# A change to a kernel

A Trainium2 kernel in raw Bass. Each change is traced through the code before it is run; then its result is given, and at the end why.

## The inputs

From the reference program:

~~~python
D_MODEL = 1024
BATCH = 1
SEQ = 256
DEPTH = 2
N_MIXERS = 2
RET_QK_DIM = 256
RET_HEADS = D_MODEL // RET_QK_DIM
RET_V_DIM = 2 * RET_QK_DIM
RET_QK = RET_HEADS * RET_QK_DIM
RET_V = RET_HEADS * RET_V_DIM
RET_CHUNK = 128
ROPE_BASE = 10000.0
DILATED_PAIRS = ((128, 1), (512, 4), (2048, 16))
ATT_GROUPS = 3
ATT_HEAD_DIM = 64
ATT_HEADS = D_MODEL // ATT_HEAD_DIM
ATT_GROUP_W = ATT_HEADS * ATT_HEAD_DIM
BAND_BLOCK = 128
NUM_BUCKETS = 32
MAX_DISTANCE = 2048
D_FF = ((8 * D_MODEL + 3 * 256 - 1) // (3 * 256)) * 256
DEEPNORM_ALPHA = (2 * DEPTH) ** 0.25
DEEPNORM_BETA = (8 * DEPTH) ** -0.25
LN_EPS = 1e-5
GN_EPS = 1e-5
D_MIX = D_MODEL
ATT_HEADS_2 = 8
ATT_HD = 64
D_ATT = ATT_HEADS_2 * ATT_HD
D_CONV = 256
CONV_GROUPS = 4
CONV_K = 31
D_RNN = 256
RNN_BLOCKS = 4
RNN_BD = D_RNN // RNN_BLOCKS
RNN_CONV_K = 4
RG_C = 8.0
Q_BLOCK = 128
EPS = 1e-6
Q0, Q1 = 0, D_ATT
K0, K1 = Q1, Q1 + D_ATT
V0, V1 = K1, K1 + D_ATT
F0, F1 = V1, V1 + ATT_HEADS_2
R0, R1 = C1, C1 + D_RNN
def setup_inputs(seed=0):
    out = dict(first_inputs(seed))
    for name, value in second_inputs(seed + 1).items():
        if name != "x":
            out[name + "_2"] = value
    return out
def setup_inputs(seed=0):
    import zlib
    import numpy as np
    out = dict(_drawn_inputs(seed))
    spreads = {}
    factors = {'rel_bias': 2.99,
     'norm1_g_2': 4.299,
     'conv_dw_b_2': 11.632,
     'conv_ln_g_2': 42.876,
     'conv_ln_b_2': 44.051,
     'rg_conv_b_2': 2.8,
     'rg_b_r_2': 24.07,
     'rg_b_i_2': 8.0,
     'norm2_g_2': 29.693,
     'final_g_2': 35.296}
    for name, (base, spread) in spreads.items():
        noise = np.random.default_rng([zlib.crc32(name.encode()), seed]).standard_normal(out[name].shape)
        drawn = base * np.exp(spread * noise) if base else spread * noise
        out[name] = __import__('jax').numpy.asarray(drawn.astype(out[name].dtype))
    for name, factor in factors.items():
        out[name] = (out[name] * factor).astype(out[name].dtype)
    return out
~~~

## The kernel

This version passes the check below. Parts that the changes do not touch are left out, as marked.

~~~python
from contextlib import ExitStack
import numpy as np
import concourse.bass as bass
from concourse import mybir
F32 = mybir.dt.float32
F32R = mybir.dt.float32r
U32 = mybir.dt.uint32
ACT = mybir.ActivationFunctionType
ALU = mybir.AluOpType
AX = mybir.AxisListType.X
P = 128
T = 256
D = 1024
DB = D // P
TILE = 1024
# ... lines 16 to 22 left out
BUCKETS, MAXD = 32, 2048
# ... lines 24 to 27 left out
NK, TOPK = 128, 16
# ... lines 29 to 35 left out
FFN_TILES = 6 * FU
ATT_TILES = 80
B2_TILES = 21 + 8 + 16 + 128 + 128
U_PICK, U_FREE = 56, 64
U_STEPS = 64
START = {"ret": 0, "ffn0": 64, "att": 64 + FFN_TILES, "ffn1": 64 + FFN_TILES + ATT_TILES}
# ... lines 42 to 47 stand in the diff
B_ORDER = [0, 5, 6, 1, 3, 2, 4] + [9 + j + 4 * m for j in range(4) for m in range(3)] + [7, 8]
PAIR = {"ret": 0, "ffn0": 8, "ffn1": 8 + FU, "b0": 8 + 2 * FU, "b1": 8 + 2 * FU + 64}
C_ID, C_ONE, C_J, C_MASK, C_IOTA, C_I16 = 0, 128, 256, 384, 512, 640
NCONST = 656
R_ROT, R_COS, R_SIN, R_D = 0, 128, 640, 1152
# ... lines 53 to 57 left out
NVEC = 276
def build(nc, stream, x_in, consts, ret_c, att_c, vecs, rg_w, keys, scratch, out):
    with ExitStack() as ctx:
# ... lines 61 to 65 left out
        xT = sb("xT", [DB, T])
        xh, xl = sb("xh", [DB, T], F32R), sb("xl", [DB, T], F32R)
        raw = sb("raw", [4, TILE])
        wh = [sb(f"wh{i}", [DB, P], F32R) for i in range(2)]
        wl = [sb(f"wl{i}", [DB, P], F32R) for i in range(2)]
        mh, ml = sb("mh", [4, T], F32R), sb("ml", [4, T], F32R)
        cst = sb("cst", [NCONST])
        vec = sb("vec", [NVEC])
# ... lines 74 to 79 left out
        ps = ctx.enter_context(nc.psum_tensor("ps", [P, 8, 512], F32))
        ps_a, ps_t, ps_x = ps[:, 0:4, :], ps[:, 4:6, :], ps[:, 6:8, :]
        acc = ps_a.rearrange("p a (b t) -> p (a b) t", b=2)
        def ar(off, *shape):
            n = int(np.prod(shape))
            v = arena[:, off:off + n]
            if len(shape) == 2:
                v = v.rearrange("p (a b) -> p a b", a=shape[0])
            elif len(shape) == 3:
                v = v.rearrange("p (a b c) -> p a b c", a=shape[0], b=shape[1])
            elif len(shape) == 4:
                v = v.rearrange("p (a b c d) -> p a b c d", a=shape[0], b=shape[1], c=shape[2])
            return v
        ident, ones = cst[:, C_ID:C_ID + P], cst[:, C_ONE:C_ONE + P]
        flip, tri = cst[:, C_J:C_J + P], cst[:, C_MASK:C_MASK + P]
# ... lines 95 to 100 stand in the diff
        x_rows = ar(8192, NC_T, D)
        rc = ar(8192, NRET)
        qk, vt, sg = ar(12288, 16, T), ar(16384, NC_T, RH * RV), ar(20480, RVB, T)
        ry, rt = ar(24576, RVB, T), ar(28672, 2, 512)
        sd, rsq = ar(29696, 2, 384), ar(30720, 4, T)
        rstat = ar(10880, 2, 2, T)
        fg, fu, fm = ar(8192, 2, 512), ar(9216, 2, 512), ar(10240, 2, 512)
        aq, ak, av = ar(8192, 24, T), ar(14336, 24, T), ar(20480, NC_T, G3 * D)
        ac = ar(26624, NATT)
        bv = ar(27904, G3, 384)
        bs = ar(2112, 2, G3, T)
        pr = ar(29056, 2, 1152)
        pt_s = ar(31360, 1152)
        ao = ar(0, DB, T)
        ast = ar(2048, 2, 8)
        q2, k2, v2 = ar(8192, 4, T), ar(9216, 4, T), ar(10240, NC_T, 512)
        fz = ar(11264, 6, T)
        ca, cg = ar(12800, 2, T), ar(13312, 2, T)
        cpad, cy = ar(13824, 2, T + 32), ar(14400, 2, T)
        xrp, xc = ar(14912, 2, T + 4), ar(15440, 2, T)
        gg, rr, ri = ar(15952, 2, T), ar(16464, 2, T), ar(16976, 2, T)
        la, aa, th, mu, bt, hs = (ar(17488 + 512 * i, 2, T) for i in range(6))
        csq, cstd = ar(20560, 2, T), ar(21072, 2, T)
        spw = ar(0, 8, 4)
        bd = ar(21632, 2, 2, P)
        p2, p2T, o2 = ar(22144, 2, 384), ar(22912, 384), ar(23296, DB, T)
        st2 = ar(25344, 2, 8)
        pq, pk = ar(8192, 16, T), ar(12288, 2, H2, P)
        sc = ar(28672, NC_T * H2, 2, P)
# ... lines 130 to 147 left out
        hid = ar(0, NK, T)
        o_rows = ar(8192, NC_T, D)
        raw_ready = [sem(f"raw_ready{i}") for i in range(4)]
        w_hi, w_lo, mm_done, evac = sem("w_hi"), sem("w_lo"), sem("mm_done"), sem("evac")
# ... lines 152 to 157 left out
        n_res, n_px, n_mean, n_cen, n_sq, n_psq, n_var, n_std, n_y, n_hi, n_lo = (
            sem(f"norm_{s}") for s in "residual pairs mean centred squares square_pairs variance std scaled "
            "hi lo".split())
# ... lines 161 to 166 left out
        a_s1, a_s, a_b, a_m1, a_m, a_e, a_p, a_t, a_tc, a_o, a_oc, a_hi, a_lo = (
            sem(f"att_{s}") for s in "scores1 scores biased max1 max exp probs turned turned_copied out out_copied hi lo".split())
# ... lines 169 to 185 left out
        NORMS = [("ln", "acc", V_LNG, V_LNB), ("ln", "acc", V_LNG + 8, V_LNB + 8),
# ... lines 187 to 190 left out
        res_before = [4 * sum(s is not None for _, s, _, _ in NORMS[:k]) for k in range(10)]
# ... lines 192 to 194 left out
        def acc_tiles(k):
            return [START["ffn0"], START["att"], START["ffn1"], START["b0"], 0,
                    START["b0"] + 29, START["b1"], START["b1"] + 29, TILES][k]
        @block.sync
        def _(sp):
            def load(slot, g):
                sp.dma_start(raw[:, slot, :], stream[bass.ds(g, 1), :, :].rearrange("a p n -> p (a n)")) \
# ... lines 202 to 224 stand in the diff
            pool.dma_start(vec[:, :], vecs).then_inc(const_in, 16)
            pool.dma_start(x_rows, x_in.rearrange("(c p) d -> p c d", p=P)).then_inc(x_in_s, 16)
            pool.wait_ge(x_turned, 1)
            pool.dma_start(rc, ret_c).then_inc(retc_in, 16)
            pool.wait_ge(n_lo, split_before[1])
# ... lines 230 to 247 left out
        def _(act):
            A = nc.scalar.activation
            steps = [0]
            def link(ins):
                steps[0] = steps[0] + 1
# ... lines 253 to 265 stand in the diff
                n = 0 if i is None else i
                act.wait_ge(mm_done, g + 1 + n * body)
                src = ps_t[0:rows, e % 2, 0:T] if src is None else src
                if back:
                    src = src.rearrange("p (c t) -> p c t", c=NC_T)[:, :, ::-1]
# ... lines 271 to 284 stand in the diff
                        hi(g0 + j + 2, i, 4)
                        evacuate(g0 + j, e0 + j, vT[:, j % 2, :], i=i, body=4)
            def one(ap, n):
                return ap[:, bass.ds(n, 1), :].rearrange("p a b -> p (a b)")
            def pair_hi(src, u, i=None, step=0, tile=0, body=0):
                n = 0 if i is None else i
                if tile:
                    act.wait_ge(mm_done, tile + n * body)
                s = 2 * (u % 2)
                A(mh[:, s:s + 2, :], src, ACT.Copy).then_inc(m_hi, 1)
            def norm(k):
                kind, source, gain, bias = NORMS[k]
                N = D
                if source == "acc":
                    act.wait_ge(mm_done, acc_tiles(k))
                    for h in range(2):
                        A(rows[:, 0, h, :], ps_a[:, 2 * h, :], ACT.Copy).then_inc(row_act, 1)
                for g in range(4):
                    if kind == "ln":
                        act.wait_ge(n_cen, 4 * ln_before[k] + g + 1)
                    elif NORMS[k][1] is not None:
# ... lines 306 to 308 left out
                    A(sq[:, 2 * g:2 * g + 2, :], xT[:, 2 * g:2 * g + 2, :], ACT.Square).then_inc(n_sq, 1)
                A(unused, ones[:, 0:1], ACT.Sqrt)
                act.wait_ge(n_var, k + 1)
                eps = V_EPS1 if kind == "ln" else V_EPS2
                A(std, ps_x[:, 1, 0:T], ACT.Sqrt, bias=vec[:, eps:eps + 1], scale=1.0 / N).then_inc(n_std, 1)
                for g in range(4 if k not in (3, 8) else 0):
# ... lines 315 to 323 stand in the diff
            hi(1)
            act.wait_ge(sp_abs, 1)
            A(spw[:, 2, :], spw[:, 1, :], ACT.Exp, scale=-1.0).then_inc(sp_exp, 1)
            act.wait_ge(x_turned, 1)
            for g in range(4):
                A(xT[:, 2 * g:2 * g + 2, :], acc[:, 2 * g:2 * g + 2, :], ACT.Copy).then_inc(x_copied, 1)
            act.wait_ge(x_copied, 4)
            A(xh[:, :, :], xT[:, :, :], ACT.Copy).then_inc(x_hi, 1)
            run(0, 0, 16, lambda n: one(qk, n))
            values(RET_V, RET_V, 16)
            run(RET_G, RET_G, 16, lambda n: one(sg, n), func=ACT.Silu)
            def ret_copy(h):
                act.wait_ge(r_y, h + 1)
                b0 = 4 * (h % 2)
                A(ry[:, 4 * h:4 * h + 4, :], acc[:, b0:b0 + 4, :], ACT.Copy).then_inc(r_yc, 1)
            ret_copy(0)
            ret_copy(1)
            for h in range(RH):
# ... lines 342 to 346 left out
                A(rstat[:, h % 2, 0, :], ps_t[:, 1, 0:T], ACT.Sqrt, bias=vec[:, V_EPS1:V_EPS1 + 1],
# ... lines 348 to 352 left out
            with act.Fori(0, 3) as i:
                for j in range(4):
                    hi(RET_O + j + 2, i, 4)
# ... lines 356 to 358 left out
            for j in range(12, 16):
                hi(RET_O + j + 2)
            norm(0)
            def ffn(k):
                name = f"ffn{k}"
                g0, e0, u0 = START[name], EV[name], PAIR[name]
                def a_tiles(g, e, u, i=None):
                    for j in range(4):
                        hi(g + j + 2, i, 12)
                        dst = (fg if j < 2 else fu)[:, u % 2, (j % 2) * T:(j % 2 + 1) * T]
                        evacuate(g + j, e + j, dst, ACT.Silu if j < 2 else ACT.Copy, i=i, body=12)
                def pair(u, tile, i=None):
                    n = 0 if i is None else i
# ... lines 372 to 375 left out
                with act.Fori(0, (FU - 1) // 2) as i:
                    A(unused, ones[:, 0:1], ACT.Silu)
                    for v in range(2):
                        b = g0 + 4 + 6 * v
                        a_tiles(b, e0 + 4 + 4 * v, v + 1, i)
                        hi(b + 4 + 2, i, 12)
                        pair(v + 1, b, i)
                        hi(b + 5 + 2, i, 12)
                b = g0 + FFN_TILES - 2
                hi(b + 2)
                hi(b + 3)
            ffn(0)
            norm(1)
            g0, e0 = START["att"], EV["att"]
            run(g0, e0, 8, lambda n: one(aq, n), scale=HD ** -0.5, back=True)
            act.wait_ge(b_vec, 1)
            for g in range(G3):
                A(bv[0:AH, g, :], ps_a[0:AH, g, 0:384], ACT.Copy).then_inc(b_vecc, 1)
            run(g0 + 8, e0 + 8, 16, lambda n: one(aq[:, 8:24, :], n), scale=HD ** -0.5, back=True)
            run(g0 + 24, e0 + 24, 24, lambda n: one(ak, n))
            values(g0 + 48, e0 + 48, 24)
            def exps1(h):
                s = h % 2
                act.wait_ge(a_m1, h + 1)
                A(pr[:, s, 0:768], pr[:, s, 0:768], ACT.Exp, bias=ast[:, s, 2:3],
# ... lines 401 to 407 left out
            def turned(h):
                s = h % 2
                act.wait_ge(a_t, h + 1)
                A(pt_s[:, 1024:1152], ps[:, 3 * s + 2, P:T], ACT.Copy).then_inc(a_tc, 1)
                A(pt_s[:, 0:512], ps[:, 6, :], ACT.Copy).then_inc(a_tc, 1)
                A(pt_s[:, 512:1024], ps[:, 7, :], ACT.Copy).then_inc(a_tc, 1)
            def outs(h):
                s, r = h % 2, 64 * (h % 2)
                act.wait_ge(a_o, h + 1)
                A(ao[r:r + HD, h // 2, :].rearrange("p (c t) -> p c t", c=NC_T),
                  ps[r:r + HD, 3 * s + 2, T:2 * T].rearrange("p (c t) -> p c t", c=NC_T)[:, :, ::-1],
                  ACT.Copy).then_inc(a_oc, 1)
                if s:
                    act.wait_ge(a_oc, h + 1)
                    A(xh[:, h // 2, :], ao[:, h // 2, :], ACT.Copy).then_inc(a_hi, 1)
# ... lines 423 to 435 left out
            for k in range(2):
# ... lines 437 to 446 left out
                def exps2(h):
# ... lines 448 to 451 left out
                    A(p2[:, s, 0:256], ps[:, s, 0:256], ACT.Exp, bias=st2[:, s, 2:3],
                      accum_out=st2[:, s, 4:5]).then_inc(act_step, 1)
                    A(p2[:, s, 256:384], ps[:, s, 256:384], ACT.Exp, bias=st2[:, s, 3:4],
                      accum_out=st2[:, s, 5:6]).then_inc(a_e, 1)
                    steps[0] += 1
                def turned2(h):
                    act.wait_ge(a_t, n0 + h + 1)
                    A(p2T, ps_x[:, 0, 0:384], ACT.Copy).then_inc(a_tc, 1)
                def out2(h):
                    r = 64 * (h % 2)
                    act.wait_ge(a_o, n0 + h + 1)
                    A(o2[r:r + HD, h // 2, :], ps_x[r:r + HD, 1, 0:T], ACT.Copy).then_inc(a_oc, 1)
                def heads_hi(j):
                    act.wait_ge(a_oc, n0 + 2 * j + 2)
                    A((mh[:, 1 + j, :] if j < 3 else xh[:, 3, :]), o2[:, j, :], ACT.Copy).then_inc(a_hi, 1)
                for p, m in enumerate(B_ORDER):
                    hi(g0 + p + 2)
                    dst, func, kw = dsts[m]
                    evacuate(g0 + p, e0 + p, dst, func, **kw)
                    j = (p - 9) // 3
                    if p == 1:
                        A(ident_r, ident, ACT.Copy).then_inc(mask_in, 1)
                        A(tri_r, tri, ACT.Copy).then_inc(mask_in, 1)
                        act.wait_ge(z_abs, k + 1)
                        link(A(fz[0:H2, 2, :], fz[0:H2, 1, :], ACT.Exp, scale=-1.0))
                        A(fz[0:H2, 3, :], fz[0:H2, 2, :], ACT.Ln, bias=ones[0:H2, 0:1]).then_inc(z_ln, 1)
                    elif p == 5:
                        act.wait_ge(rg_mm, k + 1)
                        for b in range(2):
                            c = 2 * k + b
                            A(rr[:, b, :], ps_a[:, 0, b * T:(b + 1) * T], ACT.Sigmoid,
                              bias=vec[:, V_BR + c:V_BR + c + 1]).then_inc(rg_sig, 1)
                            A(ri[:, b, :], ps_a[:, 1, b * T:(b + 1) * T], ACT.Sigmoid,
                              bias=vec[:, V_BI + c:V_BI + c + 1]).then_inc(rg_sig, 1)
# ... lines 486 to 506 left out
                A(xh[:, 6:8, :], o2[:, 6:8, :], ACT.Copy).then_inc(rg_hi, 1)
# ... lines 508 to 510 left out
                A(cstd[:, 0, :], ps_a[:, 3, T:2 * T], ACT.Sqrt, bias=vec[:, V_EPS2:V_EPS2 + 1],
                  scale=1.0 / 256).then_inc(cv_std, 1)
                act.wait_ge(cv_n, k + 1)
                for b in range(2):
                    c = 2 * k + b
                    A(o2[:, 4 + b, :], cy[:, b, :], ACT.Silu, scale=vec[:, V_CG + c:V_CG + c + 1],
                      bias=vec[:, V_CN + c:V_CN + c + 1]).then_inc(cv_o, 1)
                act.wait_ge(cv_o, 2 * k + 2)
                A(xh[:, 4:6, :], o2[:, 4:6, :], ACT.Copy).then_inc(cv_hi, 1)
                run(g0 + 21, e0 + 21, 8, lambda n: one(mix, n))
                norm(5 + 2 * k)
                gu, eu = g0 + 45, e0 + 45
                def keys_scored(j):
                    for c in range(NC_T):
                        act.wait_ge(p_s, 8 * k + 2 * j + c + 1)
                        A(sc[:, 8 * c + 2 * j:8 * c + 2 * j + 2, :, :],
                          ps_a[:, (2 * j + c) % 4, :].rearrange("p (a b c) -> p a b c", a=2, b=2), ACT.Copy) \
                            .then_inc(p_sc, 1)
                for q in range(16):
                    hi(g0 + 29 + q + 2)
# ... lines 531 to 542 stand in the diff
                A(ge, ge, ACT.Exp).then_inc(p_exp, 1)
                for j in range(U_PICK + 1, U_PICK + 4):
                    hi(gu + j + 2)
                    evacuate(gu + j, eu + j, hid[:, j, :], ACT.Gelu_apprx_tanh)
                act.wait_ge(p_t, k + 1)
                for c in range(NC_T):
                    A(pickT[:, 0:3, c * P:(c + 1) * P], ps_x[:, c, 0:384].rearrange("p (a b) -> p a b", a=3),
                      ACT.Copy).then_inc(p_tc, 1)
                for j in range(U_PICK + 4, U_FREE):
                    hi(gu + j + 2)
                    evacuate(gu + j, eu + j, hid[:, j, :], ACT.Gelu_apprx_tanh)
                def gate_rows(n):
# ... lines 555 to 557 left out
                    for j in range(4):
                        t = 4 * n + j
                        ins = A(gated[n % 3][:, j, :], oh[n % 2][:, j, :].bitcast(F32), ACT.Copy,
                                scale=gT[:, t:t + 1])
                    ins.then_inc(g_gated, 1)
                def late_hidden(n):
                    g, m, known = gu + U_FREE + n, U_FREE + n, 4 * n
                    act.wait_ge(mm_done, g + 1)
                    src = ps_t[:, (eu + m) % 2, 0:T]
                    if n:
                        if n >= 3:
                            act.wait_ge(g_late, (U_STEPS - 1) * k + n - 2)
                        A(raw_hid[n % 2][:, 0:known], src[:, 0:known], ACT.Gelu_apprx_tanh)
                    A(hid[:, m, known:T], src[:, known:T], ACT.Gelu_apprx_tanh).then_inc(evac, 1)
                def put_gates(n):
                    first = U_FREE + n + 1
                    act.wait_ge(g_mm, U_STEPS * k + n + 1)
                    if first < NK:
                        A(hid[:, first:NK, 4 * n:4 * n + 4],
                          ps_a[:, n % 4, :].rearrange("p (t m) -> p m t", t=4)[:, first:NK, :], ACT.Copy) \
# ... lines 578 to 580 left out
                for n in range(U_STEPS):
                    hi(gu + U_FREE + n + 2)
# ... lines 583 to 589 left out
                pair_hi(hid[:, 0:2, :], u0)
                pair_hi(hid[:, 2:4, :], u0 + 1)
                with act.Fori(0, 31) as i:
                    for j in range(4):
                        hi(gv + j + 2, i, 4)
                        if j % 2:
                            u = j // 2 + 2
                            pair_hi(hid[:, bass.ds(i * 4 + 2 * u, 2), :], u0 + u, i, 2, gv + j + 1, 4)
                for j in range(124, 128):
                    hi(gv + j + 2)
                norm(6 + 2 * k)
            for j in range(4):
                act.wait_ge(o_turned, j + 1)
                A(o_rows[:, j // 2, (j % 2) * 512:(j % 2 + 1) * 512], ps_a[:, j, :], ACT.Copy).then_inc(o_copied, 1)
        @block.vector
        def _(dve):
            V = nc.vector
            steps = [0]
            def link(ins, wait=True):
                steps[0] = steps[0] + 1
                ins.then_inc(dve_step, 1)
# ... lines 611 to 622 stand in the diff
                        lo(g0 + j + 2, i, 4)
            def pair_lo(src, u, i=None, step=0):
                n = 0 if i is None else i
                dve.wait_ge(m_hi, u + 1 + n * step)
                s = 2 * (u % 2)
                V.tensor_tensor(ml[:, s:s + 2, :], src, mh[:, s:s + 2, :].bitcast(F32), ALU.subtract) \
                    .then_inc(m_lo, 1)
            def norm(k):
                kind, source, gain, bias = NORMS[k]
                if source == "acc":
                    dve.wait_ge(mm_done, acc_tiles(k))
                    for h in range(2):
                        V.tensor_copy(rows[:, 1, h, :], ps_a[:, 2 * h + 1, :]).then_inc(row_dve, 1)
                elif source == "mix":
                    dve.wait_ge(evac, {2: EV["att"] + 80, 5: EV["b0"] + 29, 7: EV["b1"] + 29}[k])
                def pair_sum(g, dst, src, done):
                    V.tensor_tensor(dst[:, g, :], src[:, 2 * g, :], src[:, 2 * g + 1, :], ALU.add).then_inc(done, 1)
# ... lines 640 to 643 left out
                for g in range(4):
# ... lines 645 to 647 left out
                    if source is not None:
                        V.scalar_tensor_tensor(out=xT[:, b, :], in0=xT[:, b, :],
                                               scalar=ALPHA if kind == "ln" else 1.0, in1=src[:, b, :],
                                               op0=ALU.mult, op1=ALU.add).then_inc(n_res, 1)
                    if kind == "ln":
                        dve.wait_ge(n_res, res_before[k] + g + 1)
                        pair_sum(g, pair_x, xT, n_px)
                    elif g:
                        square_pair(g - 1)
                if kind == "ln":
                    dve.wait_ge(n_mean, ln_before[k] + 1)
                    for g in range(4):
                        b = slice(2 * g, 2 * g + 2)
                        V.scalar_tensor_tensor(out=xT[:, b, :],
                                               in0=ps_x[:, 0, 0:T].unsqueeze(1).to_broadcast([P, 2, T]),
                                               scalar=-1.0 / D, in1=xT[:, b, :], op0=ALU.mult, op1=ALU.add) \
# ... lines 664 to 666 left out
                square_pair(3)
                dve.wait_ge(n_std, k + 1)
                link(V.reciprocal(rstd, std))
                def rest(g):
                    dve.wait_ge(n_hi, split_before[k] + g + 1)
# ... lines 672 to 693 stand in the diff
                        rest(g - 1)
                if split:
                    rest(3)
# ... lines 697 to 703 stand in the diff
            lam = vec[:, V_LAM:V_LAM + 4]
            link(V.tensor_scalar(spw[:, 0, :], lam, -1.0, None, ALU.mult))
            V.tensor_tensor(spw[:, 1, :], spw[:, 0, :], lam, ALU.max).then_inc(sp_abs, 1)
            lo(0)
            lo(1)
# ... lines 709 to 722 left out
            V.tensor_tensor(xl[:, :, :], xT[:, :, :], xh[:, :, :].bitcast(F32), ALU.subtract).then_inc(x_lo, 1)
            def values(g0, v0, count, dst):
                def copy(n, j, i=None):
                    dve.wait_ge(v_turned, n + 1 + (0 if i is None else i * 4))
                    m = j if i is None else i * 4 + j
                    V.tensor_copy(dst[:, :, bass.ds(m * P, P)],
# ... lines 729 to 733 left out
                if count > 4:
                    with dve.Fori(0, count // 4 - 1) as i:
# ... lines 736 to 738 left out
                copy(v0 + count - 1, count - 1)
            run(0, 16)
# ... lines 741 to 762 left out
            def ret_centre(h):
                yh = ry[:, 4 * h:4 * h + 4, :]
                dve.wait_ge(r_mean, h + 1)
                V.scalar_tensor_tensor(out=yh, in0=ps_t[:, 0, 0:T].unsqueeze(1).to_broadcast([P, 4, T]),
# ... lines 767 to 782 left out
            with dve.Fori(0, 3) as i:
# ... lines 784 to 830 left out
            def att_max(h, c):
# ... lines 832 to 838 left out
                first, end, w = (0, 768, T) if c else (768, 1152, P)
# ... lines 840 to 853 left out
            def mixed_rest(src, count, first, end):
                dve.wait_ge(a_hi, count)
                V.tensor_tensor(xl[:, first:end, :], src[:, first:end, :], xh[:, first:end, :].bitcast(F32),
                                ALU.subtract).then_inc(a_lo, 1)
# ... lines 858 to 875 left out
            for k in range(2):
# ... lines 877 to 925 left out
                def heads_lo(j):
                    dve.wait_ge(a_hi, DB + 4 * k + j + 1)
                    high, low = (mh[:, 1 + j, :], ml[:, 1 + j, :]) if j < 3 else (xh[:, 3, :], xl[:, 3, :])
                    V.tensor_tensor(low, o2[:, j, :], high.bitcast(F32), ALU.subtract).then_inc(a_lo, 1)
                def mixed_lo(hi_done, lo_done, first):
                    dve.wait_ge(hi_done, k + 1)
                    b = slice(first, first + 2)
                    V.tensor_tensor(xl[:, b, :], o2[:, b, :], xh[:, b, :].bitcast(F32), ALU.subtract).then_inc(lo_done, 1)
# ... lines 934 to 953 left out
                V.tensor_tensor(decay_r[32:32 + H2, :], z[5], decay_r[0:H2, :].bitcast(F32), ALU.subtract)                     .then_inc(cum_done, 1)
# ... lines 955 to 1039 left out
                gu = g0 + 45
# ... lines 1041 to 1045 left out
                def count(ins):
# ... lines 1047 to 1053 left out
                for i in range(8):
                    pick[0] = 0
                    n = 8 * (i % 2) + 2 * (i // 2)
                    def tile():
                        so_far(i)
                        lo(g0 + 29 + at[0] + 2)
                        at[0] += 1
# ... lines 1061 to 1099 left out
                    for a in range(2):
                        count(V.max_index(ci[:, a, 8:16], sv[:, a, 8:16], cand2[:, a, :]))
                    count(V.tensor_tensor(ge[:, n:n + 2, :], sv, sv[:, :, 0:1].to_broadcast([P, 2, 16]),
                                          ALU.subtract))
                    tile()
                    count(V.tensor_single_scalar(cr[:, 0, :, :], ci, 4, ALU.logical_shift_right))
                    count(V.tensor_single_scalar(cr[:, 1, :, :], ci, 15, ALU.bitwise_and))
                    so_far(i)
                    count(V.tensor_copy(crf, cr))
# ... lines 1109 to 1119 left out
                assert at[0] <= 16 + U_PICK
                for j in range(at[0] - 16 + 2, U_PICK + 4):
                    lo(gu + j)
# ... lines 1123 to 1127 left out
                for j in range(U_PICK + 4, U_FREE + 2):
                    lo(gu + j)
# ... lines 1130 to 1138 left out
                def weigh(n):
# ... lines 1140 to 1143 left out
                    h = hid[:, 0:known, 4 * n:4 * n + 4]
                    V.tensor_tensor(h, h, ps_a[:, n % 4, :].rearrange("p (t m) -> p m t", t=4)[:, 0:known, :],
                                    ALU.mult).then_inc(g_mul, 1)
                def late_weigh(n):
                    dve.wait_ge(evac, e0 + 45 + U_FREE + n + 1)
                    dve.wait_ge(g_put, (U_STEPS - 1) * k + n)
                    h = hid[:, U_FREE + n, 0:4 * n]
# ... lines 1151 to 1153 left out
                for n in range(U_STEPS):
                    lo(gu + U_FREE + n + 2)
# ... lines 1156 to 1161 left out
                pair_lo(hid[:, 0:2, :], u0)
                pair_lo(hid[:, 2:4, :], u0 + 1)
                with dve.Fori(0, 31) as i:
                    for j in range(4):
                        lo(gv + j + 2, i, 4)
                        if j % 2:
                            u = j // 2 + 2
                            pair_lo(hid[:, bass.ds(i * 4 + 2 * u, 2), :], u0 + u, i, 2)
# ... lines 1170 to 1173 left out
        def _(pe):
            M = nc.tensor.matmul
            def passes(out_ap, parts_l, parts_r, first=True, last=True, skip=False):
                (lh, ll), (rh, rl) = parts_l, parts_r
                M(out_ap, lh, rh, start=first, stop=False, skip_group_check=skip)
# ... lines 1179 to 1195 stand in the diff
                wait_tile(b, i, body)
                pe.wait_ge(m_lo, u + 1 + (0 if i is None else i * ustep))
                s = 2 * (u % 2) + j
                for c in range(NC_T):
# ... lines 1200 to 1213 stand in the diff
                    pe.wait_ge(evac, e + 1 + (0 if i is None else i * 4))
                    if n >= 2:
                        pe.wait_ge(v_copied, n - 1 + (0 if i is None else i * 4))
                    for c in range(NC_T):
                        ins = nc.tensor.transpose(ps_x[:, n % 2, c * P:(c + 1) * P],
                                                  vT[:, (n - v0) % 2, c * P:(c + 1) * P], ident)
                    ins.then_inc(v_turned, 1)
                for j in range(4):
                    tile_a(g0 + j, e0 + j)
                    if j:
                        turn(v0 + j - 1)
                if count > 4:
                    with pe.Fori(0, count // 4 - 1) as i:
                        for j in range(4):
                            tile_a(g0 + 4 + j, e0 + 4 + j, i, 4, 4)
                            turn(v0 + 3 + j, i)
                turn(v0 + count - 1)
                pe.wait_ge(v_copied, v0 + count)
            def norm(k):
                kind, source, gain, bias = NORMS[k]
# ... lines 1234 to 1243 left out
                if kind == "ln":
                    for g in range(4):
                        pe.wait_ge(n_px, 4 * ln_before[k] + g + 1)
                        ins = M(ps_x[:, 0, 0:T], ones, pair_x[:, g, :], start=(g == 0), stop=(g == 3))
                    ins.then_inc(n_mean, 1)
                for g in range(4):
                    pe.wait_ge(n_psq, 4 * k + g + 1)
                    ins = M(ps_x[:, 1, 0:T], ones, pair_sq[:, g, :], start=(g == 0), stop=(g == 3))
# ... lines 1252 to 1254 left out
            for c in range(NC_T):
                for b in range(DB):
# ... lines 1257 to 1259 left out
            for j in range(4):
                tile_a(j, j)
            run(tile_a, 4, 4, 12)
            values(RET_V, RET_V, 0, 16)
            pe.wait_ge(retc_in, 16)
            for n in range(16):
                tile_a(RET_G + n, RET_G + n)
                if n % 2 == 0:
# ... lines 1268 to 1270 left out
                    for j in range(2):
                        ins = M(ps_x[:, b % 2, j * T:(j + 1) * T], rc[:, R_ROT:R_ROT + P], qk[:, 2 * b + j, :],
# ... lines 1273 to 1275 left out
            def ret_scores(h):
                if h >= 2:
                    pe.wait_ge(r_sd, h - 1)
                for j in range(2):
                    dst = ps_x[:, h % 2, 0:T] if j == 0 else ps_x[:, h % 2, T:T + P]
                    for b in range(2):
                        ins = M(dst, qk[:, 8 + 2 * h + b, j * P:(j + 1) * P], qk[:, 2 * h + b, j * P:T],
                                start=(b == 0), stop=(b == 1))
                ins.then_inc(r_s, 1)
            def ret_values(h):
# ... lines 1286 to 1288 left out
                for b in range(4):
                    c0 = h * RV + b * P
                    dst = acc[:, 4 * (h % 2) + b, :]
                    M(dst, vt[:, 0, c0:c0 + P], sd[:, h % 2, 0:T], start=True, stop=False)
# ... lines 1293 to 1376 left out
            for h in range(AH):
# ... lines 1378 to 1381 left out
                for g in range(G3):
                    dst = ps[:, 6 + g // 2, (g % 2) * T:(g % 2) * T + T]
                    nc.tensor.transpose(dst[:, 0:P], pr[:, s, 768 + g * P:768 + (g + 1) * P], ident)
                    nc.tensor.transpose(dst[:, P:T], pr[:, s, g * T:g * T + P], ident)
                for g in range(G3):
                    dst = ps[:, 7, T + g * P:T + (g + 1) * P] if g < 2 else ps[:, 3 * s + 2, P:T]
# ... lines 1388 to 1396 left out
                dst = ps[r:r + HD, 3 * s + 2, T:2 * T]
# ... lines 1398 to 1404 left out
            pe.wait_ge(a_lo, DB)
# ... lines 1406 to 1410 left out
            for k in range(2):
                g0, e0 = START[f"b{k}"], EV[f"b{k}"]
                n0, v0 = AH + H2 * k, 40 + 4 * k
                def rnn_gates():
                    pe.wait_ge(xc_done, k + 1)
                    pe.wait_ge(bd_in, 16 * (k + 1))
                    for m in range(2):
                        for b in range(2):
                            ins = M(ps_a[:, m, b * T:(b + 1) * T], bd[:, m, b, :], xc[:, b, :], start=True, stop=True)
# ... lines 1420 to 1426 left out
                def att2_scores(h):
# ... lines 1428 to 1437 left out
                    for c in (1, 0):
                        w = T if c else P
                        o = 0 if c else T
                        dst = ps[:, s, o:o + w]
                        M(dst, q2[r:r + HD, hp, c * P:(c + 1) * P], k2[r:r + HD, hp, 0:w], start=True, stop=False)
                        M(dst, decayed, decay_r[:, 0:w], start=False, stop=False)
                        ins = M(dst[:, w - P:w], ident_r, tri_r, start=False, stop=True)
# ... lines 1445 to 1453 left out
                def att2_out(h):
# ... lines 1455 to 1459 left out
                    dst = ps_x[r:r + HD, 1, 0:T]
                    M(dst, v2[:, 0, h * HD:(h + 1) * HD], p2T[:, 0:T], start=True, stop=False)
                    M(dst[:, P:T], v2[:, 1, h * HD:(h + 1) * HD], p2T[:, T:T + P], start=False, stop=True) \
                        .then_inc(a_o, 1)
                for p in range(21):
                    tile_a(g0 + p, e0 + p, norm=4 + 2 * k if p == 0 else None)
# ... lines 1466 to 1480 left out
                def conv_sum(src, ready, at, done):
                    pe.wait_ge(ready, k + 1)
                    for b in range(2):
                        ins = M(ps_a[:, 3, at:at + T], ones, src[:, b, :], start=(b == 0), stop=(b == 1))
                    ins.then_inc(done, 1)
                def tile_mixed(b, e, blocks=range(DB), first=0, last=DB - 1):
                    for c in blocks:
                        if c < 4:
                            pe.wait_ge(a_lo, DB + 4 * k + c + 1)
# ... lines 1490 to 1496 stand in the diff
                conv_sum(cy, cv_y, 0, cv_mean)
                for b in (21, 22):
                    wait_tile(g0 + b, None, 0)
                    wait_free(e0 + b, None, 0)
# ... lines 1501 to 1511 left out
                def key_scores(j):
                    pe.wait_ge(evac, e0 + 29 + 4 * j + 4)
                    pe.wait_ge(k_in, 16 * (k + 1))
                    for c in range(NC_T):
                        if j >= 2:
                            pe.wait_ge(p_sc, 8 * k + 2 * j + c - 3)
                        for h in (2 * j, 2 * j + 1):
                            for s in range(2):
                                o = (h % 2) * 256 + s * P
                                ins = M(ps_a[:, (2 * j + c) % 4, o:o + P], pq[:, 2 * h + s, c * P:(c + 1) * P],
                                        pk[:, s, h, :], start=True, stop=True)
                        ins.then_inc(p_s, 1)
                for q in range(16):
# ... lines 1525 to 1535 stand in the diff
                for c in range(NC_T):
                    for m, src in enumerate((ee[:, 0, :, :], ee[:, 1, :, :], ge)):
                        ins = nc.tensor.transpose(ps_x[:, c, m * P:(m + 1) * P],
                                                  src[:, 8 * c:8 * c + 8, :].rearrange("p h j -> p (h j)"), ident)
                ins.then_inc(p_t, 1)
                for j in range(U_PICK + 4, U_FREE):
                    tile_a(g0 + 45 + j, e0 + 45 + j)
                def gates(n):
# ... lines 1544 to 1549 left out
                    for j in range(4):
                        ins = M(ps_a[:, n % 4, j * P:(j + 1) * P], gated[n % 3][:, j, :],
                                oh[n % 2][:, 4 + j, :].bitcast(F32), start=True, stop=True)
                    ins.then_inc(g_mm, 1)
                for n in range(U_STEPS):
                    tile_a(g0 + 45 + U_FREE + n, e0 + 45 + U_FREE + n)
# ... lines 1556 to 1558 left out
                for j in range(4):
                    tile_b(gv + j, u0 + j // 2, j % 2, first=(j == 0))
                with pe.Fori(0, 31) as i:
                    for j in range(4):
                        tile_b(gv + 4 + j, u0 + 2 + j // 2, j % 2, i=i, body=4, ustep=2)
                norm(6 + 2 * k)
            for c in range(NC_T):
                for b in range(DB):
                    pe.wait_ge(n_y, 32 + b // 2 + 1)
                    ins = nc.tensor.transpose(ps_a[:, 2 * c + b // 4, (b % 4) * P:(b % 4 + 1) * P],
                                              yn[:, b, c * P:(c + 1) * P], ident)
# ... lines 1570 to 1597 left out
def bias_one_hots():
# ... lines 1599 to 1601 left out
    half = BUCKETS // 2
    d = np.maximum(delta, 1).astype(np.float32)
    large = half + (np.log(d / half) / np.float32(np.log(MAXD / half)) * half).astype(np.int32)
    bucket = np.where(delta < half, delta, np.minimum(large, BUCKETS - 1))
# ... lines 1606 to 1684 left out
~~~

## The check

Each version is built for the chip and then run in the instruction-level simulator with its race detector on. The run must end, and the outputs must be finite and agree with the reference within bounds. A version can fail by a data race, a semaphore race, a deadlock, NaN or inf, wrong values, a read of memory that it has not written, or a refusal by the build. The simulator fills memory that was never written with NaN and refuses most reads of bytes that still belong to an earlier tile.

## Change 1, to the kernel above

~~~diff
--- before.py
+++ after.py
@@ -42,6 +42,16 @@
 START["b0"] = START["ffn1"] + FFN_TILES
 START["b1"] = START["b0"] + B2_TILES
 TILES = START["b1"] + B2_TILES
+WHOLE = {START[f"b{k}"] + p for k in range(2) for p in (5, 8, 11, 14, 17, 20)}
+WHOLE |= {START[f"b{k}"] + 29 + x for k in range(2) for x in range(8, 16 + U_PICK) if x % 4 == 3}
+SPLIT = [b for b in range(TILES) if b not in WHOLE]
+SPLITS_BEFORE = [0]
+for b in range(TILES):
+    SPLITS_BEFORE.append(SPLITS_BEFORE[-1] + (b not in WHOLE))
+def half(b):
+    return SPLITS_BEFORE[b] % 2
+def splits_in(b, body):
+    return SPLITS_BEFORE[b + body] - SPLITS_BEFORE[b] if body else 0
 EV = {"ret": 0, "ffn0": 48, "att": 48 + 4 * FU, "ffn1": 48 + 4 * FU + 80}
 EV["b0"] = EV["ffn1"] + 4 * FU
 EV["b1"] = EV["b0"] + 173
@@ -95,6 +105,7 @@
         iota, iota16 = cst[:, C_IOTA:C_IOTA + P], cst[:, C_I16:C_I16 + 16]
         mix, sq, yn = ar(0, DB, T), ar(2048, DB, T), ar(4096, DB, T)
         rows = ar(0, NC_T, 2, 512)
+        yn_of = lambda k: ar(16384, DB, T) if k in (5, 7) else yn
         pair_x, pair_sq = ar(4096, 4, T), ar(5120, 4, T)
         std, rstd = ar(6144, T), ar(6400, T)
         vT = ar(7168, 2, T)
@@ -202,23 +213,34 @@
                     .then_inc(raw_ready[slot], 16)
             for g in range(4):
                 load(g, g)
+            def free(b, i=None, body=0):
+                n = 0 if i is None else i
+                if b - 4 in WHOLE:
+                    sp.wait_ge(mm_done, b - 3 + n * body)
+                else:
+                    sp.wait_ge(w_lo, SPLITS_BEFORE[b - 4] + 1 + n * splits_in(b - 4, body))
             def one_by_one(first, sources):
                 for b, g in enumerate(sources, first):
-                    sp.wait_ge(w_lo, b - 3)
+                    free(b)
                     load(b % 4, g)
-            def in_order(first, end):
-                a, z = (first + 3) // 4, end // 4
-                one_by_one(first, range(first, 4 * a))
-                with sp.Fori(a, z) as i:
-                    for s in range(4):
-                        sp.wait_ge(w_lo, i * 4 + (s - 3))
-                        load(s, i * 4 + s)
-                one_by_one(4 * z, range(4 * z, end))
+            def in_order(first, end, body=4):
+                a = (first + 3) // 4 * 4
+                n = (end - a) // body
+                one_by_one(first, range(first, a))
+                with sp.Fori(0, n) as i:
+                    for s in range(body):
+                        free(a + s, i, body)
+                        load(s % 4, i * body + (a + s))
+                one_by_one(a + n * body, range(a + n * body, end))
+            def three_mixers(g0):
+                one_by_one(g0, [g0 + j for j in B_ORDER])
+                in_order(g0 + 21, g0 + 41)
+                in_order(g0 + 41, g0 + 41 + 64, 8)
             in_order(4, START["b0"])
-            one_by_one(START["b0"], [START["b0"] + j for j in B_ORDER])
-            in_order(START["b0"] + 21, START["b1"])
-            one_by_one(START["b1"], [START["b1"] + j for j in B_ORDER])
-            in_order(START["b1"] + 21, TILES)
+            three_mixers(START["b0"])
+            in_order(START["b0"] + 105, START["b1"])
+            three_mixers(START["b1"])
+            in_order(START["b1"] + 105, TILES)
         @block.gpsimd
         def _(pool):
             pool.dma_start(cst[:, :], consts).then_inc(const_in, 16)
@@ -253,13 +275,13 @@
                 ins.then_inc(act_step, 1)
                 act.wait_ge(act_step, steps[0])
             def hi(b, i=None, body=0):
-                if i is None and b >= TILES:
+                if i is None and b >= TILES or b in WHOLE:
                     return
                 n = 0 if i is None else i
                 act.wait_ge(raw_ready[b % 4], 16 * (b // 4 + 1) + n * (4 * body))
                 if b >= 2:
-                    act.wait_ge(mm_done, (b - 1) + n * body)
-                A(wh[b % 2][:, :, :], raw[:, b % 4, :].rearrange("p (a b) -> p a b", a=DB), ACT.Copy) \
+                    act.wait_ge(mm_done, SPLIT[SPLITS_BEFORE[b] - 2] + 1 + n * body)
+                A(wh[half(b)][:, :, :], raw[:, b % 4, :].rearrange("p (a b) -> p a b", a=DB), ACT.Copy) \
                     .then_inc(w_hi, 1)
             def evacuate(g, e, dst, func=ACT.Copy, i=None, body=0, ebody=0, scale=1.0, bias=None,
                          src=None, rows=P, back=False):
@@ -271,14 +293,14 @@
                     dst = dst.rearrange("p (c t) -> p c t", c=NC_T)
                 kw = {} if bias is None else {"bias": bias}
                 A(dst, src, func, scale=scale, **kw).then_inc(evac, 1)
-            def run(g0, e0, count, dst, **kw):
+            def run(g0, e0, count, dst, body=4, **kw):
                 func = kw.get("func", ACT.Copy)
-                with act.Fori(0, count // 4) as i:
+                with act.Fori(0, count // body) as i:
                     if func != ACT.Copy:
                         A(unused, ones[:, 0:1], func)
-                    for j in range(4):
-                        hi(g0 + j + 2, i, 4)
-                        evacuate(g0 + j, e0 + j, dst(i * 4 + j), i=i, body=4, **kw)
+                    for j in range(body):
+                        hi(g0 + j + 2, i, body)
+                        evacuate(g0 + j, e0 + j, dst(i * body + j), i=i, body=body, **kw)
             def values(g0, e0, count):
                 with act.Fori(0, count // 4) as i:
                     for j in range(4):
@@ -315,9 +337,9 @@
                     act.wait_ge(n_y, 4 * k + g + 1)
                     if kind == "ln":
                         for b in (2 * g, 2 * g + 1):
-                            ins = A(xh[:, b, :], yn[:, b, :], ACT.Identity, bias=vec[:, bias + b:bias + b + 1])
+                            ins = A(xh[:, b, :], yn_of(k)[:, b, :], ACT.Identity, bias=vec[:, bias + b:bias + b + 1])
                     else:
-                        ins = A(xh[:, 2 * g:2 * g + 2, :], yn[:, 2 * g:2 * g + 2, :], ACT.Copy)
+                        ins = A(xh[:, 2 * g:2 * g + 2, :], yn_of(k)[:, 2 * g:2 * g + 2, :], ACT.Copy)
                     ins.then_inc(n_hi, 1)
             act.wait_ge(const_in, 32)
             hi(0)
@@ -531,12 +553,12 @@
                     evacuate(g0 + 29 + q, e0 + 29 + q, pq[:, q, :])
                     if q in (4, 8, 12):
                         keys_scored(q // 4 - 1)
-                for q in range(4):
+                for q in range(8):
                     hi(gu + q + 2)
                     evacuate(gu + q, eu + q, hid[:, q, :], ACT.Gelu_apprx_tanh)
                     if q == 0:
                         keys_scored(3)
-                run(gu + 4, eu + 4, U_PICK - 4, lambda n: one(hid[:, 4:U_PICK, :], n), func=ACT.Gelu_apprx_tanh)
+                run(gu + 8, eu + 8, U_PICK - 8, lambda n: one(hid[:, 8:U_PICK, :], n), body=8, func=ACT.Gelu_apprx_tanh)
                 hi(gu + U_PICK + 2)
                 evacuate(gu + U_PICK, eu + U_PICK, hid[:, U_PICK, :], ACT.Gelu_apprx_tanh)
                 act.wait_ge(pick_step, 8 * PICK_STEPS * (k + 1))
@@ -611,12 +633,12 @@
                 if wait:
                     dve.wait_ge(dve_step, steps[0])
             def lo(b, i=None, body=0):
-                if i is None and b >= TILES:
+                if i is None and b >= TILES or b in WHOLE:
                     return
                 n = 0 if i is None else i
-                dve.wait_ge(w_hi, b + 1 + n * body)
-                V.tensor_tensor(wl[b % 2][:, :, :], raw[:, b % 4, :].rearrange("p (a b) -> p a b", a=DB),
-                                wh[b % 2][:, :, :].bitcast(F32), ALU.subtract).then_inc(w_lo, 1)
+                dve.wait_ge(w_hi, SPLITS_BEFORE[b] + 1 + n * splits_in(b, body))
+                V.tensor_tensor(wl[half(b)][:, :, :], raw[:, b % 4, :].rearrange("p (a b) -> p a b", a=DB),
+                                wh[half(b)][:, :, :].bitcast(F32), ALU.subtract).then_inc(w_lo, 1)
             def run(g0, count):
                 with dve.Fori(0, count // 4) as i:
                     for j in range(4):
@@ -672,22 +694,22 @@
                     b = slice(2 * g, 2 * g + 2)
                     if kind == "ln":
                         for c in (2 * g, 2 * g + 1):
-                            ins = V.scalar_tensor_tensor(out=xl[:, c, :], in0=yn[:, c, :],
+                            ins = V.scalar_tensor_tensor(out=xl[:, c, :], in0=yn_of(k)[:, c, :],
                                                          scalar=vec[:, bias + c:bias + c + 1],
                                                          in1=xh[:, c, :].bitcast(F32),
                                                          op0=ALU.add, op1=ALU.subtract)
                     else:
-                        ins = V.tensor_tensor(xl[:, b, :], yn[:, b, :], xh[:, b, :].bitcast(F32), ALU.subtract)
+                        ins = V.tensor_tensor(xl[:, b, :], yn_of(k)[:, b, :], xh[:, b, :].bitcast(F32), ALU.subtract)
                     ins.then_inc(n_lo, 1)
                 split = k not in (3, 8)
                 for g in range(4):
                     for b in (2 * g, 2 * g + 1):
-                        ins = V.scalar_tensor_tensor(out=yn[:, b, :], in0=xT[:, b, :],
+                        ins = V.scalar_tensor_tensor(out=yn_of(k)[:, b, :], in0=xT[:, b, :],
                                                      scalar=vec[:, gain + b:gain + b + 1], in1=rstd,
                                                      op0=ALU.mult, op1=ALU.mult)
                         if k == 3:
                             link(ins)
-                            ins = V.tensor_scalar(xT[:, b, :], yn[:, b, :], vec[:, bias + b:bias + b + 1], None,
+                            ins = V.tensor_scalar(xT[:, b, :], yn_of(k)[:, b, :], vec[:, bias + b:bias + b + 1], None,
                                                   ALU.add)
                     ins.then_inc(n_y, 1)
                     if split and g:
@@ -697,7 +719,7 @@
                 dve.wait_ge(n_y, 4 * (k + 1))
                 if kind == "ln" and split:
                     for b in range(DB):
-                        link(V.tensor_scalar(xT[:, b, :], yn[:, b, :], vec[:, bias + b:bias + b + 1], None,
+                        link(V.tensor_scalar(xT[:, b, :], yn_of(k)[:, b, :], vec[:, bias + b:bias + b + 1], None,
                                              ALU.add), wait=(b == DB - 1))
             dve.wait_ge(const_in, 32)
             V.tensor_tensor(head_rows[:, :], ident[:, 0:H2], ident[:, 32:32 + H2], ALU.add).then_inc(rows_in, 1)
@@ -1179,17 +1201,26 @@
                 M(out_ap, lh, rl, start=False, stop=False, skip_group_check=skip)
                 return M(out_ap, ll, rh, start=False, stop=last, skip_group_check=skip)
             def wait_tile(b, i, body):
-                pe.wait_ge(w_lo, b + 1 + (0 if i is None else i * body))
+                pe.wait_ge(w_lo, SPLITS_BEFORE[b] + 1 + (0 if i is None else i * splits_in(b, body)))
             def wait_free(e, i, ebody):
                 if e >= 2:
                     pe.wait_ge(evac, e - 1 + (0 if i is None else i * ebody))
             def tile_a(b, e, i=None, body=0, ebody=0, norm=None):
+                if b in WHOLE:
+                    pe.wait_ge(raw_ready[b % 4], 16 * (b // 4 + 1) + (0 if i is None else i * (4 * body)))
+                    wait_free(e, i, ebody)
+                    y = yn if (b - START["b0"]) % B2_TILES < 29 else yn_of(5)
+                    for c in range(DB):
+                        ins = M(ps_t[:, e % 2, 0:T], raw[:, b % 4, c * P:(c + 1) * P], y[:, c, :],
+                                start=(c == 0), stop=(c == DB - 1))
+                    ins.then_inc(mm_done, 1)
+                    return
                 wait_tile(b, i, body)
                 wait_free(e, i, ebody)
                 for c in range(DB):
                     if norm is not None and c % 2 == 0:
                         pe.wait_ge(n_lo, split_before[norm] + c // 2 + 1)
-                    ins = passes(ps_t[:, e % 2, 0:T], (wh[b % 2][:, c, :], wl[b % 2][:, c, :]),
+                    ins = passes(ps_t[:, e % 2, 0:T], (wh[half(b)][:, c, :], wl[half(b)][:, c, :]),
                                  (xh[:, c, :], xl[:, c, :]), c == 0, c == DB - 1)
                 ins.then_inc(mm_done, 1)
             def tile_b(b, u, j, first=False, last=False, i=None, body=0, ustep=0):
@@ -1200,14 +1231,14 @@
                     t = slice(c * P, (c + 1) * P)
                     for h in range(2):
                         ins = passes(ps_a[:, 2 * h + c, :], (mh[:, s, t], ml[:, s, t]),
-                                     (wh[b % 2][:, 4 * h:4 * h + 4, :].rearrange("p a b -> p (a b)"),
-                                      wl[b % 2][:, 4 * h:4 * h + 4, :].rearrange("p a b -> p (a b)")),
+                                     (wh[half(b)][:, 4 * h:4 * h + 4, :].rearrange("p a b -> p (a b)"),
+                                      wl[half(b)][:, 4 * h:4 * h + 4, :].rearrange("p a b -> p (a b)")),
                                      first, last, skip=True)
                 ins.then_inc(mm_done, 1)
-            def run(tile, g0, e0, count):
-                with pe.Fori(0, count // 4) as i:
-                    for j in range(4):
-                        tile(g0 + j, e0 + j, i, 4, 4)
+            def run(tile, g0, e0, count, body=4):
+                with pe.Fori(0, count // body) as i:
+                    for j in range(body):
+                        tile(g0 + j, e0 + j, i, body, body)
             def values(g0, e0, v0, count):
                 def turn(n, i=None):
                     e = e0 + n - v0
@@ -1490,7 +1521,7 @@
                         else:
                             pe.wait_ge(cv_lo if c < 6 else rg_lo, k + 1)
                         at, (rh, rl) = (1 + c, (mh, ml)) if c < 3 else (c, (xh, xl))
-                        ins = passes(ps_t[:, e % 2, 0:T], (wh[b % 2][:, c, :], wl[b % 2][:, c, :]),
+                        ins = passes(ps_t[:, e % 2, 0:T], (wh[half(b)][:, c, :], wl[half(b)][:, c, :]),
                                      (rh[:, at, :], rl[:, at, :]), c == first, c == last)
                     if last in blocks:
                         ins.then_inc(mm_done, 1)
@@ -1525,11 +1556,11 @@
                     tile_a(g0 + 29 + q, e0 + 29 + q, norm=5 + 2 * k if q == 0 else None)
                     if q in (4, 8, 12):
                         key_scores(q // 4 - 1)
-                for q in range(4):
+                for q in range(8):
                     tile_a(g0 + 45 + q, e0 + 45 + q)
                     if q == 0:
                         key_scores(3)
-                run(tile_a, g0 + 49, e0 + 49, U_PICK - 4)
+                run(tile_a, g0 + 53, e0 + 53, U_PICK - 8, 8)
                 for j in range(U_PICK, U_PICK + 4):
                     tile_a(g0 + 45 + j, e0 + 45 + j)
                 pe.wait_ge(p_e, k + 1)
~~~

### Trace

Step 1. The diff in order.
- Constants: WHOLE, SPLIT, SPLITS_BEFORE (SB below), `half`, `splits_in`.
- `yn_of`: arena 16384..18432 for norms 5 and 7.
- sync: `free` waits on mm_done or w_lo before a load into raw slot b % 4; `in_order` gains a body; `three_mixers` is new.
- ACT: `hi` skips WHOLE tiles, waits on mm_done through SPLIT, and writes wh[half(b)]; `run` gains a body; norm reads `yn_of`; the hidden loops use 8 peeled tiles and body 8.
- DVE: `lo` counts w_hi through SB; norm writes `yn_of`.
- PE: `wait_tile` counts through SB; WHOLE tiles multiply F32 raw by F32 yn into ps_t; tile_b and tile_mixed index by `half`; `run` gains a body.

Step 2. Numbers. D_FF = (8959 // 768) * 256 = 2816, which is 22 blocks. `(FU - 1) // 2` trips of two pairs with six tiles each, over 22 gate blocks, give FU = 11 (the line itself is left out). FFN_TILES = 66. START: ffn0 64, att 130, ffn1 210, b0 276, B2_TILES = 301, b1 577, TILES 878. So b0 is 0 mod 4 and b1 is 1 mod 4. WHOLE for b0: 281, 284, 287, 290, 293, 296, then 316, 320, ... 376. WHOLE for b1: 582, 585, 588, 591, 594, 597, then 617, 621, ... 677.

Step 3. Does the F32 product read a complete y? In b0 tile 276 waits for all four n_lo groups of norm 4 before its last product. Each `rest` waits for n_hi, which ACT raises after n_y. PE therefore follows the yn writes before tile 281. For norm 5, tile 305 waits the same way and the first reader is 316. Operands are SBUF F32 on both sides and the output is PSUM, with N = 256, so one bank suffices. The kinds of norms 4 to 7 are in left-out lines; an RMS kind would make yn equal xh + xl.

Step 4. Is y overwritten while it is read? The hidden rows are 256 words each, so hid[16:24] lies on the old yn at 4096..6144. That explains the move to 16384, which is hid[64:72]. Those rows are written from tile gu + 64 on, after the last whole tile gu + 55. Buffers gg, rr, ri, la and aa overlap 16384..18432, but norm 5 starts after the evacuated mix tiles, which need the rg result. The selection buffers are declared in left-out lines, so overlap with them stays open.

Step 5. Do the weight halves survive the loops? ACT's body-8 run makes hi for y = 10..17 past gu, with wholes 11 and 15: six splits per trip, so `half` keeps its parity. For y = 12 the two previous splits are 10 and 9, hence mm_done for 9; one trip later y = 20 needs 17, which is 9 + 8. On the last trip y = 50..57, wholes 51 and 55 match. PE's run covers y = 8..55 with the same period, its evac wait advances by 8, and raw_ready advances by 32, two loads per slot. DVE's tiles there are unrolled. These counts agree.

Step 6. ACT's `run(g0 + 21, ..., 8)` calls hi from g0 + 23, past the whole tile at g0 + 20 and before the one at g0 + 40. DVE's loop for this stretch is left out; `splits_in` over tiles there from g0 + 23 would be 4.

Step 7. The sync loops for b0. `in_order(297, 317)`: a = 300, n = 4. At s = 0, b - 4 = 296 is WHOLE, so the wait is mm_done ≥ 297 + 4n. On trip 1 this means tile 300 finished, stronger than needed; tiles up to 303 are already loaded, so it does not block itself. s = 1..3 use bases 297, 298, 299, each with splits_in = 4. `in_order(317, 381, 8)`: a = 320, seven trips, wholes at s = 0 and 4, the others advance by 6. The tail 376..380 is static, and 380 waits on mm_done of 376. `in_order(381, 577)` has bases 380 onward with no wholes. All consistent.

Step 8. The sync loops for b1, where the alignment differs. `in_order(598, 618)`: a = 600, n = (618 - 600) // 4 = 4 trips. At s = 0, b - 4 = 596 is a split tile, so the wait is `w_lo >= SPLITS_BEFORE[596] + 1 + n * splits_in(596, 4)`. Does the stride hold? splits_in(596, 4) = SB[600] - SB[596], over 596, 597, 598, 599, and 597 is WHOLE, so it is 3. Let S = SB[596].
- Trip 0, load 600: w_lo ≥ S + 1, tile 596 split. Right.
- Trip 1, load 604 over 600: needs SB[600] + 1 = S + 4; the wait is S + 4. Right.
- Trip 2, load 608 over 604: SB[604] = S + 7, so S + 8 is needed; the wait is S + 7. That is met when tile 603 is split.
- Trip 3, load 612 over 608: S + 12 needed, wait S + 10.

Step 9. Does another wait on the sync queue cover trip 2? The preceding ones are trip 1's: s = 1 is mm_done ≥ 598 + 4 = 602; s = 2 is w_lo for 602; s = 3 has base 599, SB[599] + 1 + 4 = S + 7, tile 603 only. None covers `lo(604)`. ACT's `hi(604)` waits for mm_done ≥ 603 and comes after hi(603), so it need not have read raw[:, 0, :] when w_lo reaches S + 7. The DMA of tile 608 then writes slot 0 with nothing ordering it after ACT's and DVE's reads of tile 604. On trip 3 the load for 612 is likewise allowed before 608 is split, with s = 3 of trip 2 giving only S + 11.

Step 10. Is it only formal? hi(604) is held by the matmuls of 602, whereas w_lo for 603 is held only by those of 601. The load can start before the read begins, and the Trainium skill states that a DMA is ordered for a kernel author only through waits on semaphores. The same slot semaphore raw_ready[0] could also receive two loads unordered with ACT's wait, a secondary fault of the same line.

Step 11. The remaining sync loops. `in_order(618, 682, 8)`: a = 620, bases 616..623, wholes 617 and 621 fall at s = 1 and 5, the others advance by 6, seven trips to 675. The tail 676..681 is static, and 681 waits on mm_done of 677. `in_order(682, 878)` starts at base 680, beyond the wholes. No further mismatch.

Step 12. Weighing. The shortfall at tiles 608 and 612 follows from printed lines and exists on every schedule. The consequence met first should be the DMA write over raw slot 0 against the reads of tile 604; wrong weights would be the result if unchecked, and the raw_ready mixture is a weaker alternative report. No deadlock is expected, since the faulty wait is too weak. The forecast is a data race in the second three-mixer block.

Verdict before the run: it fails with a data race (chance of passing: 5 in 100).

### Result

The version failed with a data race.

~~~text
RaceCondition: Single-core race (core 0)
WRITE(raw) without proper synchronization with prior op READ(raw) which is Activation instruction #1815, but this WRITE is only synchronized with Activation instructions through #1813. The current op is SDMA packets on HWDGE queue of SP (qSPDynamicHW) engines 0,1,2,3,4,5,6,7,8,9,10,11,12,13,14,15 (#608 on engine 0).
Prior Instruction I-3744 : ACT Activation wait:S[mm_done]>=R[Activation_tmp_3741] out=[dt.float32r@wh0_set:[[1024, 128], [1, 1024]]] in=[dt.float32@raw_set:[[4096, 128], [1, 1024]], 0, 1, 0] func=ActivationFunctionType.Copy  update:S[w_hi]++1
Current Instruction I-428 :  SP DMACopy out=[dt.float32@raw_set:[[4096, 128], [1, 1024]], R64[SP_bcreg0_lo:SP_bcreg0_hi]] in=[dt.float32@stream_dram_set:R[SP_tmp_426][[1024, 128], [1, 1024]], R64[SP_bcreg0_lo:SP_bcreg0_hi]] queue=qSPDynamicHW mode=Copy oob_is_err=True cce_op=AluOpType.bypass single_packet=False ant_dge_precooked=True  update:S[raw_ready0]+=16
~~~

## Trying a fix

Steps 8 and 9 found this. I-428 matches the load of tile 608. Activation #1813 is `hi(603)`, #1814 tile 601's evacuation, and #1815 `hi(604)`, writing wh0. Bases must start past 597; peeling `g0 + 21` to `g0 + 24` does so. Other printed sync strides hold.

~~~diff
--- before.py
+++ after.py
@@ -234,6 +234,6 @@
                 one_by_one(a + n * body, range(a + n * body, end))
             def three_mixers(g0):
-                one_by_one(g0, [g0 + j for j in B_ORDER])
-                in_order(g0 + 21, g0 + 41)
+                one_by_one(g0, [g0 + j for j in B_ORDER + list(range(21, 25))])
+                in_order(g0 + 25, g0 + 41)
                 in_order(g0 + 41, g0 + 41 + 64, 8)
             in_order(4, START["b0"])
~~~

For b1 the loop now starts at tile 604 with bases 600 to 603, three trips and strides of 4; 616 and 617 are static. For b0 it starts at 304 with bases 300 to 303, three trips, and 316 static. Every load still occurs once, in slot order. The main risk is a hidden second fault: selection buffers in left-out lines may overlap `yn_of(5)`, or a left-out loop may count splits wrongly. A pass is more likely than not. Chance of passing: 85 in 100.

The patched version passed the check.

The pass bears out the count. The message reports only the load of 608; that of 612 rests on step 8. No chip ran it. The patch cures the fault and gives up only loop size: four more static loads per block. `in_order` still assumes an even window. "Activation #1813 is `hi(603)`" is likely, not printed: that count rests on left-out lines. "Bases must start past 597" holds only for this stride; another stride would also do.

## Why change 1 failed

A wait on w_lo inside `in_order` is exact only if each trip's window but the last holds as many raising tiles as the window at its base. For tile 608 the stride of 3, from the window with tile 597, asks for the split of 603 and not for that of 604. The count follows from the code. The Trainium skill's DMA page says that the issuing sequencer does any semaphore wait before it dispatches a DMA, so a wait that is too short lets the load go early. The original kernel split every tile and waited `i * 4 + (s - 3)`, which is 605 for tile 608. A chip could load wrong weights too (not run).

The trace in hindsight. The forecast was right. Step 8 decided it by counting the stride against the splits, and step 9 closed the other routes; both hold.

Step 3 (norm kinds), step 4 (selection buffers) and step 6 (DVE's loop) rested on left-out lines. The pass of the patched version speaks for those three in the simulator only. Step 10's second fault, two loads in flight on raw_ready[0], comes from the same short wait. The patched version does not have it, because the corrected wait follows the split of the tile in the slot.

To carry over. When only some tiles raise a semaphore, a loop wait of base plus trip times stride is exact only with the same number of raising tiles in every trip's window but the last. If it falls below the needed count on any trip, that wait does not order the load after the reads, and unless another wait covers them nothing does; if it lies above, it is safe as long as that count can be reached without the load that it holds back. Recount the first window against the later ones for each block's alignment, here 0 and 1 modulo 4.
